# A change to a kernel

A Trainium2 kernel in Tile. Each change is traced through the code before it is run; then its result is given, and at the end why.

## The inputs

From the reference program:

~~~python
D_MODEL = 1024
BATCH = 1
SEQ = 1024
DEPTH = 2
A_HEAD_DIM = 64
A_HEADS = D_MODEL // A_HEAD_DIM
D_A = A_HEADS * A_HEAD_DIM
LORA_W = 64
LORA_A = 64
RWKV_GN_EPS = 64e-5
POOL_WINDOWS = (2, 4, 8, 16)
POOL_GROUPS = 4
D_B = 3 * D_MODEL // 4
POOL_CH = D_B // POOL_GROUPS
C_HEAD_DIM = 64
D_C = 3 * D_MODEL // 4
C_HEADS = D_C // C_HEAD_DIM
DILATION_GROUPS = ((128, 1), (512, 4), (2048, 16))
C_HEADS_PER_GROUP = C_HEADS // len(DILATION_GROUPS)
D_C_OUT = C_HEADS_PER_GROUP * C_HEAD_DIM
ROPE_THETA = 10000.0
Q_BLOCK = 128
N_SHIFT = 3 * D_A + 2 * LORA_W + 2 * LORA_A
SPLIT_SIZES = (N_SHIFT, D_A, D_B, D_B, D_C, D_C, D_C, D_C_OUT, D_MODEL, D_MODEL, D_MODEL)
N_IN = sum(SPLIT_SIZES)
DEEPNORM_ALPHA = (2 * DEPTH) ** 0.25
DEEPNORM_BETA = (8 * DEPTH) ** -0.25
LN_EPS = 1e-5
kernel_name = "hybrid_rwkv7_pool_dilated_attn_encoder"
_drawn_inputs = setup_inputs
def setup_inputs(seed: int = 0) -> dict:
    key = jax.random.key(seed)
    ks = jax.random.split(key, 24)
    f32 = jnp.float32
    L = DEPTH
    nrm = lambda kk, shape, s: jax.random.normal(kk, shape, f32) * s
    return {
        "x": nrm(ks[0], (BATCH, SEQ, D_MODEL), 1.0),
        "w_in": nrm(ks[1], (L, D_MODEL, N_IN), D_MODEL ** -0.5),
        "b_in": nrm(ks[2], (L, N_IN), 0.02),
        "rwkv_mu": jax.random.uniform(ks[3], (L, 2, N_SHIFT), f32, 0.0, 0.5),
        "rwkv_w0": jax.random.uniform(ks[4], (L, 2, D_A), f32, -6.0, 1.0),
        "rwkv_w_up": nrm(ks[5], (L, 2, LORA_W, D_A), 0.1),
        "rwkv_a0": nrm(ks[6], (L, 2, D_A), 0.5),
        "rwkv_a_up": nrm(ks[7], (L, 2, LORA_A, D_A), 0.1),
        "rwkv_k_k": 0.85 + nrm(ks[8], (L, D_A), 0.05),
        "rwkv_k_a": 1.0 + nrm(ks[9], (L, D_A), 0.05),
        "rwkv_r_k": nrm(ks[10], (L, A_HEADS, A_HEAD_DIM), 0.1),
        "rwkv_gn_g": 1.0 + nrm(ks[11], (L, D_A), 0.05),
        "rwkv_gn_b": nrm(ks[12], (L, D_A), 0.02),
        "pool_w": nrm(ks[13], (L, POOL_GROUPS, POOL_CH, POOL_CH), POOL_CH ** -0.5),
        "pool_b": nrm(ks[14], (L, D_B), 0.02),
        "pool_scale": 1.0 + nrm(ks[15], (L, D_B), 0.05),
        "proj_a": nrm(ks[16], (L, D_A, D_MODEL), DEEPNORM_BETA * D_A ** -0.5),
        "proj_b": nrm(ks[17], (L, D_B, D_MODEL), DEEPNORM_BETA * D_B ** -0.5),
        "proj_c": nrm(ks[18], (L, D_C_OUT, D_MODEL), DEEPNORM_BETA * D_C_OUT ** -0.5),
        "w_out": nrm(ks[19], (L, D_MODEL, D_MODEL), DEEPNORM_BETA * D_MODEL ** -0.5),
        "ln_g": 1.0 + nrm(ks[20], (L, D_MODEL), 0.05),
        "ln_b": nrm(ks[21], (L, D_MODEL), 0.02),
    }
def setup_inputs(seed=0):
    import zlib
    import numpy as np
    out = dict(_drawn_inputs(seed))
    spreads = {}
    factors = {'b_in': 8.0,
     'rwkv_w_up': 8.0,
     'rwkv_a0': 3.933,
     'rwkv_a_up': 3.141,
     'rwkv_k_k': 30.3,
     'rwkv_k_a': 8.0,
     'rwkv_r_k': 2.836,
     'rwkv_gn_g': 8.0,
     'rwkv_gn_b': 34.794,
     'pool_b': 8.0,
     'pool_scale': 8.0,
     'proj_c': 7.073}
    for name, (base, spread) in spreads.items():
        noise = np.random.default_rng([zlib.crc32(name.encode()), seed]).standard_normal(out[name].shape)
        drawn = base * np.exp(spread * noise) if base else spread * noise
        out[name] = __import__('jax').numpy.asarray(drawn.astype(out[name].dtype))
    for name, factor in factors.items():
        out[name] = (out[name] * factor).astype(out[name].dtype)
    return out
~~~

## The kernel

This version passes the check below. Parts that the changes do not touch are left out, as marked.

~~~python
from contextlib import ExitStack
import numpy as np
import concourse.bass as bass
import concourse.tile as tile
from concourse import mybir
from concourse._compat import with_exitstack
F32 = mybir.dt.float32
F32R = mybir.dt.float32r
F16 = mybir.dt.float16
AF = mybir.ActivationFunctionType
ALU = mybir.AluOpType
AX = mybir.AxisListType
PSUM = bass.MemoryType.PSUM
DRAM = bass.MemoryType.DRAM
DEPTH, S, D = 2, 1024, 1024
ZA, PB, ZB, QC, KC, VC, ZC, GA, GB, GC = 3328, 4352, 5120, 5888, 6656, 7424, 8192, 8448, 9472, 10496
CDEC = -0.5 * float(np.exp(-0.5))
ALPHA = float((2 * DEPTH) ** 0.25)
# ... lines 19 to 22 left out
for _n, _w in (("ident", 128), ("ones", 128), ("pedge", 102), ("mscf", 128), ("mscb", 128), ("scf", 256), ("scb", 256),
# ... lines 24 to 29 left out
def make_consts():
# ... lines 31 to 34 left out
    put("ident", np.eye(128, dtype=np.float32))
# ... lines 36 to 44 left out
    for nm, b in (("lvf", 0), ("lvb", 1)):
        ms = []
        for m in (1, 2, 4, 8, 16, 32):
            if b == 0:
                ms.append(((s // m) % 2 == 1) & (t // m == s // m - 1))
            else:
                ms.append(((s // m) % 2 == 0) & (t // m == s // m + 1))
# ... lines 52 to 70 left out
    j = np.arange(256)[None, :]
    for n, off in (("am0", 0), ("am1", 64), ("am2", 128)):
        put(n, np.where(np.abs(j - off - q) <= 64, 0, NEG).astype(np.float32))
    jj = np.arange(128)[None, :]
    put("am3", np.where(jj // 64 == q // 64, 0, NEG).astype(np.float32))
    inv = np.power(np.float32(10000.0), -np.arange(0, 64, 2, dtype=np.float32) / np.float32(64))
    ang = np.arange(1024, dtype=np.float32)[:, None] * inv[None, :].astype(np.float32)
    ang = np.concatenate([ang, ang], 1).T
    sg = np.where(np.arange(64) < 32, -1.0, 1.0).astype(np.float32)[:, None]
    put("cos", two(np.cos(ang)))
    put("sin", two(np.sin(ang) * sg))
# ... lines 82 to 87 stand in the diff
    def __init__(self, fn, steps, needs=(), gives=(), ring=None, chain=True, rows=0.5, side=()):
        self.fn, self.steps, self.needs, self.gives, self.ring, self.chain, self.rows = fn, steps, tuple(needs), tuple(gives), ring, chain, rows
        self.side = side
class Feed:
    def __init__(self, queues):
        self.q = [list(q) for q in queues]
        self.n = sum(t.count for q in self.q for t in q)
        self.th = []
        self.nxt = None
        self.tok = {}
    def work(self):
        return 640.0 * self.n
    def draw(self):
        live = [q for q in self.q if q]
        if not live:
            return None
        for q in live:
            if all(n in self.tok for n in q[0].needs):
# ... lines 106 to 108 left out
        return self.n
    def __getitem__(self, i):
        while len(self.th) <= i:
            if self.nxt is None:
                self.nxt = self.draw()
            self.th += self.nxt
            self.nxt = self.draw()
        return self.th[i]
class Sched:
    def __init__(self):
        self.clock = {"P": 0.0, "D": 0.0, "A": 0.0, "G": 0.0, "S": 0.0}
# ... lines 120 to 147 stand in the diff
        if feed:
            fi = len(streams)
            streams.append(feed)
# ... lines 151 to 164 stand in the diff
                    continue
                th = s[pos[i]]
                if any(n not in self.tok for n in th.needs):
                    continue
                r = rdy[i] if th.chain else 0.0
                for n in th.needs:
                    r = max(r, self.tok[n])
                e = th.steps[0][0] if th.steps else "P"
# ... lines 173 to 186 stand in the diff
                key = (max(0.0, st - now - 30.0) if st >= 0 else -1.0, i)
                if bk is None or key < bk:
                    best, bk = i, key
            if best < 0:
                raise RuntimeError("stuck: " + "; ".join(f"{s[p].fn.__qualname__} {[n for n in s[p].needs if n not in self.tok]}" for s, p in zip(streams, pos) if p < len(s)))
            th = streams[best][pos[best]]
# ... lines 193 to 199 stand in the diff
                LOG(th.fn, th.steps)
            th.fn()
            t = rdy[best] if th.chain else 0.0
            for n in th.needs:
                t = max(t, self.tok[n])
            if th.ring:
                t = max(t, self.rings[th.ring[0]][th.ring[1] - 1])
            p0 = None
            for e, ns in th.steps:
                t = max(t, ck[e])
                if e == "P" and p0 is None:
                    p0 = t
                t = self.pe(t, ns, th.rows) if e == "P" else t + ns
                ck[e] = t if e != "S" else t - 0.8 * ns
                t += HOP
            if LOG is not None:
                MODEL.append((p0, ck["P"]))
            for e, ns in th.side:
                ck[e] = max(ck[e], ck["P"]) + ns
            if th.ring:
                r = self.rings[th.ring[0]]
                for _ in range(th.ring[1]):
                    r.pop(0)
                    r.append(t)
            rdy[best] = max(rdy[best], t)
            for g in th.gives:
                self.tok[g] = t
# ... lines 227 to 231 left out
def trunk(ctx: ExitStack, tc: tile.TileContext, a: dict, out, dbg=None):
    nc = tc.nc
    dbg = dbg or {}
    gp = ctx.enter_context(tc.tile_pool(name="glob", bufs=1))
    wp = ctx.enter_context(tc.tile_pool(name="wts", bufs=2))
    pp = ctx.enter_context(tc.tile_pool(name="par", bufs=1))
    psd = ctx.enter_context(tc.tile_pool(name="psd", bufs=2, space=PSUM))
    psm = ctx.enter_context(tc.tile_pool(name="psm", bufs=2, space=PSUM))
    pst = ctx.enter_context(tc.tile_pool(name="pst", bufs=2, space=PSUM))
    pss = ctx.enter_context(tc.tile_pool(name="pss", bufs=1, space=PSUM))
    dr = ctx.enter_context(tc.tile_pool(name="scr", bufs=1, space=DRAM))
    tt = nc.vector.tensor_tensor
    stt = nc.vector.scalar_tensor_tensor
# ... lines 245 to 249 left out
        return cst[:, o:o + w]
    ident, ones = C("ident"), C("ones")
    eps = gp.tile([128, 4], F32, name="eps")
    nc.vector.memset(eps[:, 0:1], 1e-12)
    nc.vector.memset(eps[:, 1:2], 64e-5)
    nc.vector.memset(eps[:, 2:3], 1e-5)
    nc.vector.memset(eps[:, 3:4], 1.0)
    xh = gp.tile([128, 8, 1024], F32R, name="xh")
    xl = gp.tile([128, 8, 1024], F32R, name="xl")
    oa = dr.tile([1024, 1024], F32, name="oa")
# ... lines 260 to 282 stand in the diff
                 ("gnb", 8), ("pb", 6), ("psc", 6), ("lng", 8), ("lnb", 8)):
        PB_[n] = (_o, r)
        _o += r
    for n, r in (("bh", 90), ("c0", 26), ("w0h", 16), ("a0h", 16), ("ka5", 8), ("ka1", 8), ("gng4", 8), ("gnb4", 8), ("ps4", 6), ("pbs", 6)):
        PB_[n] = (_o, r)
        _o += r
    NCOL = _o
    pc = {}
    def load_params(l):
        t = pp.tile([128, NCOL], F32, tag="pc", name="pc")
        groups = [["b"], ["mu0", "mu1", "w0", "a0", "kk", "ka", "rk", "gng", "gnb"], ["pb", "psc", "lng", "lnb"]]
        rv = lambda ap: ap.rearrange("(r p) -> r p", p=128)
        zv = lambda ap: ap.rearrange("z (r p) -> (z r) p", p=128)
        src = {"b": rv(a["b_in"][l]), "mu0": rv(a["rwkv_mu"][l, 0]), "mu1": rv(a["rwkv_mu"][l, 1]),
# ... lines 297 to 299 left out
               "lng": rv(a["ln_g"][l]), "lnb": rv(a["ln_b"][l])}
        for g in groups:
            st = pp.tile([128, 128], F32, tag="pst", name="pst_")
            r0 = 0
            base = PB_[g[0]][0]
            for n in g:
                r = PB_[n][1]
                nc.sync.dma_start(out=st[r0:r0 + r, :], in_=src[n])
                r0 += r
            ps = psm.tile([128, 128], F32, tag="m", name="psp")
            nc.tensor.transpose(ps[:, 0:r0], st[0:r0, :], ident[0:r0, 0:r0])
            nc.vector.tensor_copy(t[:, base:base + r0], ps[:, 0:r0])
        def P(n, i=0, w=1):
            o, r = PB_[n]
            return t[:, o + i:o + i + w]
# ... lines 315 to 321 left out
        tt(out=all_("c0"), in0=all_("mu0"), in1=all_("mu1"), op=ALU.add)
        ts(out=all_("c0"), in0=all_("c0"), scalar1=-1.0, scalar2=1.0, op0=ALU.mult, op1=ALU.add)
        ts(out=all_("ka1"), in0=all_("ka"), scalar1=-0.5, scalar2=1.0, op0=ALU.mult, op1=ALU.add)
        tt(out=all_("pbs"), in0=all_("pb"), in1=all_("ps4"), op=ALU.mult)
        pc["P"] = P
    def xr(k, h):
        return xh[:, k, h * 512:(h + 1) * 512], xl[:, k, h * 512:(h + 1) * 512]
    class Dense:
# ... lines 330 to 334 left out
        def dma_to(self, i):
            while self.n_dma <= min(i, len(self.pieces) - 1):
                src, k0, n = self.pieces[self.n_dma]
                r = wp.tile([128, 4, 128], F32, tag="wr", name="wr", bufs=3)
# ... lines 339 to 344 left out
        def split_to(self, i):
            while self.n_split <= min(i, len(self.pieces) - 1):
# ... lines 347 to 349 left out
                hi = wp.tile([128, 4, 128], F32R, tag="wh", name="wh", bufs=2)
                lo = wp.tile([128, 4, 128], F32R, tag="wl", name="wl", bufs=2)
                nc.scalar.copy(hi[:, 0:n, :], r[:, 0:n, :])
                nc.gpsimd.tensor_tensor(out=lo[:, 0:n, :], in0=r[:, 0:n, :], in1=hi[:, 0:n, :], op=ALU.subtract)
                self.cur[self.n_split] = (hi, lo)
                self.n_split += 1
        def tile(self, *args, **kw):
            return self.lazy(*args, **kw).thunks()
        def lazy(self, src, nk, rhs, evac, halves=(0, 1), needs=(), **kw):
            b = Bag()
            b.needs, b.count = tuple(needs), nk * len(halves)
            b.thunks = lambda: self.make(src, nk, rhs, evac, halves, needs, **kw)
            return b
        def make(self, src, nk, rhs, evac, halves=(0, 1), needs=(), gives=(), ev=(("A", 570.0),)):
            ids = []
            for k0 in range(0, nk, 4):
                ids.append(len(self.pieces))
                self.pieces.append((src, k0, min(4, nk - k0)))
            st = {}
            out_ = []
            def mm(pi, kk, h):
                def fn():
                    if pi == 0 and kk == 0:
                        st[h] = psd.tile([128, 512], F32, tag="d", name="psdn")
                    if kk == 0 and h == halves[0]:
                        self.split_to(ids[pi])
                        self.dma_to(ids[pi] + 2)
                    if kk == 1 and h == halves[0]:
                        self.split_to(ids[pi] + 1)
                    hi, lo = self.cur[ids[pi]]
# ... lines 380 to 388 left out
            for pi in range(len(ids)):
                for h in halves:
                    for kk in range(min(4, nk - 4 * pi)):
                        last = 4 * pi + kk == nk - 1
# ... lines 393 to 398 left out
    dn = Dense()
    sc = Sched()
    def rwkv(l):
        P = pc["P"]
        w_in = a["w_in"][l]
        with ExitStack() as es:
            bp = es.enter_context(tc.tile_pool(name="rbig", bufs=1))
            rp = es.enter_context(tc.tile_pool(name="ring", bufs=2))
            dt_ = es.enter_context(tc.tile_pool(name="dtmp", bufs=1))
# ... lines 408 to 426 left out
            def raw_evac(col, key):
                def ev(h, ps):
                    if h == 0:
                        t = bp.tile([128, 1026], F32, tag="raw", name="raw", bufs=2)
                        nc.gpsimd.memset(t[:, 0:1], 0.0)
                        nc.gpsimd.memset(t[:, 1025:1026], 0.0)
                        J[key] = t
                    act(J[key][:, 1 + 512 * h:513 + 512 * h], ps, AF.Identity, bias=P("b", col))
# ... lines 435 to 460 left out
            def z_evac(j):
                col = 26 + j
                def ev(h, ps):
                    if h == 0:
                        J["sz", j] = bp.tile([128, 1024], F32, tag="sz", name="sz")
                    s = J["sz", j][:, 512 * h:512 * h + 512]
                    zb = bp.tile([128, 512], F32, tag="o1", name="zb", bufs=2)
                    act(s, ps, AF.Tanh, bias=P("bh", col), scale=0.5)
                    act(zb, ps, AF.Identity, bias=P("b", col))
                    stt(out=s, in0=s, scalar=1.0, in1=zb, op0=ALU.add, op1=ALU.mult)
                return ev
            def g_evac(j):
                col = GA // 128 + j
                def ev(h, ps):
                    t = bp.tile([128, 512], F32, tag="o1", name="gt", bufs=2)
                    act(t, ps, AF.Tanh, bias=P("bh", col), scale=0.5)
                    nc.gpsimd.dma_start(out=sga[j * 128:(j + 1) * 128, h * 512:(h + 1) * 512], in_=t)
# ... lines 478 to 481 left out
            def pair_uv(j):
                o = []
                def tr(gs, tg, par):
                    tiles = [2 * gs[0], 2 * gs[0] + 1, 2 * gs[1], 2 * gs[1] + 1]
                    def fn():
                        v = J["vt", j]
                        if par == 0:
                            J["uvps"] = ps = psm.tile([128, 4, 128], F32, tag="m", name="psv")
                            for i in range(4):
                                nc.tensor.transpose(ps[:, i, :], v[:, tiles[i] * 128:(tiles[i] + 1) * 128], ident)
                            for q in gs:
                                J["uv", j, q] = rp.tile([128, 4, 128], F32, tag=tg, name="uv", bufs=2)
                        ps = J["uvps"]
                        for qq in range(2):
                            nc.scalar.copy(J["uv", j, gs[qq]][64:128, par::2, :], ps[64 * par:64 * par + 64, 2 * qq:2 * qq + 2, :])
# ... lines 497 to 504 left out
            def pair_kk(j):
# ... lines 506 to 509 left out
                def f4(h):
                    def fn():
                        ps = psm.tile([128, 512], F32, tag="m", name="psk")
                        s = J["sq"][:, h * 512:(h + 1) * 512]
                        nc.tensor.matmul(ps, lhsT=ones, rhs=s, start=True, stop=True)
                        act(s, ps, AF.Ln, bias=eps[:, 0:1])
# ... lines 516 to 530 left out
                mr = mixes(("r", j), j, once(("rt", j), lambda: bp.tile([128, 1024], F32, tag="r", name="r")),
# ... lines 532 to 535 left out
            def pair_bonus(j):
# ... lines 537 to 541 left out
                def f2(h):
                    def fn():
                        ps = psm.tile([128, 512], F32, tag="m", name="psb")
                        sl = slice(h * 512, (h + 1) * 512)
                        nc.tensor.matmul(ps, lhsT=ones, rhs=J["rkk"][:, sl], start=True, stop=True)
                        stt(out=J["bv", j][:, sl], in0=ps, scalar=0.25, in1=J["vt", j][:, sl], op0=ALU.mult, op1=ALU.mult)
# ... lines 548 to 550 left out
            def prep(j, d, q):
# ... lines 552 to 554 left out
                Q = 4 * j + q
# ... lines 556 to 607 left out
                    def fn():
                        if h == 0:
                            J["sc", d, q % 2] = rp.tile([128, 4, 2, 128], F32, tag=f"sc{d}", name="sc")
                        sc = J["sc", d, q % 2]
                        ar, nk = J["ar", d, q % 2], J["nk", d, q % 2]
                        ps = psm.tile([128, 4, 128], F32, tag="m", name="pssc")
                        hs = slice(64 * h, 64 * h + 64)
                        for c in range(4):
                            nc.tensor.matmul(ps[:, c, :], lhsT=nk[hs, c].rearrange("p a t -> p (a t)"),
                                             rhs=ar[hs, c].rearrange("p a t -> p (a t)"), start=True, stop=True)
                        tt(out=sc[:, :, h, :], in0=ps, in1=bcm(msc[d], 4), op=ALU.mult)
# ... lines 619 to 651 left out
                    def fn():
                        ps = pst.tile([128, 4, 64], F32, tag="t", name="pst2")
                        mm8(ps, L["nh"], L["T"])
                        tt(out=L["X"], in0=ps, in1=bcm(lv[d][i], 4), op=ALU.mult)
# ... lines 656 to 660 left out
                    def fn():
                        if i < 5:
                            ps = pst.tile([128, 2, 4, 64], F32, tag="t", name="pst3")
                            mm8(ps[:, 0], L["U"], L["X"])
                            mm8(ps[:, 1], L["X"], L["U"])
                            p0, p1 = half(ps[:, 0], m, d), half(ps[:, 1], m, 1 - d)
                            t0, t1 = half(L["T"], m, d), half(L["U"], m, 1 - d)
                            tt(out=t0, in0=p0, in1=t0, op=ALU.add)
                            tt(out=t1, in0=p1, in1=t1, op=ALU.add)
                        else:
                            ps = pst.tile([128, 4, 64], F32, tag="t", name="pst3")
                            mm8(ps, L["U"], L["X"])
                            hs = slice(32 * d, 32 * d + 32)
                            tt(out=L["T"][:, :, hs], in0=ps[:, :, hs], in1=L["T"][:, :, hs], op=ALU.add)
# ... lines 675 to 707 left out
            def seq(j, d, q):
                o = []
                Q = 4 * j + q
# ... lines 711 to 722 left out
                            nc.tensor.matmul(p[0:64, 64 * h:64 * h + 64], lhsT=J["sc", d, b][64:128, c, h, 0:64],
                                             rhs=J["uv", j, gq][64:128, c, 64 * h:64 * h + 64], start=False, stop=True,
                                             skip_group_check=True)
# ... lines 726 to 730 left out
                            nc.tensor.matmul(p[0:64, 128 + 64 * h:192 + 64 * h], lhsT=J["sc", d, b][0:64, c, h, 0:64],
                                             rhs=st["rs"][:, 64 * h:64 * h + 64], start=False, stop=True, skip_group_check=True)
# ... lines 733 to 741 left out
                            nc.tensor.matmul(p[64:128, 64 * h:64 * h + 64], lhsT=J["sc", d, b][:, c, h, 64:128],
                                             rhs=J["uv", j, gq][:, c, 64 * h:64 * h + 64], start=False, stop=True, skip_group_check=True)
# ... lines 744 to 788 left out
                    def fn():
                        ps = psm.tile([128, 4, 128], F32, tag="m", name="psy")
                        for i in range(4):
                            nc.tensor.transpose(ps[:, i, :], J["y", j][:, 4 * g + i, :], ident)
                        o1 = bp.tile([128, 512], F32, tag="o1", name="o1", bufs=2)
                        sl = slice(512 * g, 512 * g + 512)
                        act(o1, ps.rearrange("p a b -> p (a b)"), AF.Identity, bias=P("gnb4", j), scale=P("gng4", j))
                        tt(out=o1, in0=o1, in1=J["bv", j][:, sl], op=ALU.add)
                        tt(out=o1, in0=o1, in1=J["sz", j][:, sl], op=ALU.mult)
                        nc.gpsimd.dma_start(out=oa[j * 128:(j + 1) * 128, sl], in_=o1)
# ... lines 799 to 831 left out
            for j in range(NJ):
                for q in range(4):
                    for d in range(2):
                        x_, y_, z_ = prep(j, d, q)
# ... lines 836 to 839 left out
            feed = Feed([dense, gates])
# ... lines 841 to 843 left out
        act(dst, ps, AF.Tanh, bias=pc["P"]("bh", col), scale=0.5)
        act(zb, ps, AF.Identity, bias=pc["P"]("b", col))
        stt(out=dst, in0=dst, scalar=1.0, in1=zb, op0=ALU.add, op1=ALU.mult)
    def attention(l, och, ocl):
        P = pc["P"]
        w_in = a["w_in"][l]
        with ExitStack() as es:
# ... lines 851 to 870 left out
            def qkv_evac(n, ct, col, dil):
                def ev(h, ps):
                    if h == 0:
                        J[n, ct] = a2.tile([128, 1024], F32, tag="raw" + n, name="raw" + n)
                    dst = J[n, ct].rearrange("p (r i) -> p i r", r=dil)[:, h * (512 // dil):(h + 1) * (512 // dil), :]
                    act(dst, ps.rearrange("p (i r) -> p i r", r=dil), AF.Identity, bias=P("b", col))
# ... lines 877 to 897 left out
            def vtrans(ct, slot, dil, prev):
                offs = VO if dil == 1 else list(range(0, 1024, 128))
                o = []
                for g0 in range(0, len(offs), 4):
                    def fn(g0=g0):
                        n = min(4, len(offs) - g0)
                        ps = psm.tile([128, 4, 128], F32, tag="m", name="psv")
                        for i in range(n):
                            nc.tensor.transpose(ps[:, i, :], J["v", ct][:, offs[g0 + i]:offs[g0 + i] + 128], ident)
                        nc.scalar.copy(vts[slot][:, g0:g0 + n, :, 0:64], ps[:, 0:n, :].rearrange("p n (h c) -> p n h c", h=2))
                    o.append(Th(fn, [("P", 428.0), ("A", 478.0)], needs=([("raw", "v", ct)] + prev) if g0 == 0 else (), ring=("m", 1),
                                gives=[("vt", ct)] if g0 + 4 >= len(offs) else ()))
# ... lines 910 to 927 left out
            def unit(ct, slot, h, u, spec, first, last):
# ... lines 929 to 932 left out
                hs = slice(64 * h, 64 * h + 64)
# ... lines 934 to 1010 left out
            dense, ro, vt, un, cb = [], [], [], [[], []], []
            for n, ct in enumerate(order):
                dil = DIL[ct // 2]
                prev = [("att", order[n - 2], h) for h in range(2)] if n >= 2 else []
                for nm, base in (("q", QC), ("k", KC), ("v", VC)):
                    col = base // 128 + ct
                    nd = prev if nm != "v" else ([("vt", order[n - 2])] if n >= 2 else [])
                    dense += dn.tile(w_in[:, col * 128:(col + 1) * 128], 8, xr, qkv_evac(nm, ct, col, dil), needs=nd, gives=[("raw", nm, ct)])
# ... lines 1019 to 1024 left out
            for i in range(2):
                col = ZC // 128 + i
                dense += dn.tile(w_in[:, col * 128:(col + 1) * 128], 8, xr, szc_evac(i), gives=[("szc", i)], ev=(("A", 1140.0), ("D", 600.0)))
            cbs = [combine(t) for t in range(8)]
            sc.run([ro, vt, un[0], un[1], cbs[0] + cbs[2] + cbs[4] + cbs[6], cbs[1] + cbs[3] + cbs[5] + cbs[7], dense])
    def pool(l, obh, obl):
        P = pc["P"]
        w_in = a["w_in"][l]
        with ExitStack() as es:
            bp = es.enter_context(tc.tile_pool(name="pbig", bufs=1))
            b2 = es.enter_context(tc.tile_pool(name="pring", bufs=2))
            edge = C("pedge").rearrange("p (i e) -> p i e", e=17)
            J = {}
            def p_evac(i):
                def ev(h, ps):
                    if h == 0:
                        J["p", i] = t = b2.tile([128, 1041], F32, tag="pt", name="pt")
                        nc.gpsimd.memset(t[:, 0:9], 0.0)
                        nc.gpsimd.memset(t[:, 1033:1041], 0.0)
                    act(J["p", i][:, 9 + 512 * h:521 + 512 * h], ps, AF.Identity, bias=P("b", PB // 128 + i))
                return ev
            def mixed(i):
                H = i // 3
                def f1():
                    t = b2.tile([128, 1041], F32, tag="cs", name="cs", bufs=1)
                    J["cs"] = t
                    nc.vector.tensor_tensor_scan(out=t, data0=eps[:, 3:4].to_broadcast([128, 1041]), data1=J["p", i], initial=0.0,
                                                 op0=ALU.mult, op1=ALU.add)
                def f2():
                    cs = J["cs"]
                    J["w"] = w = b2.tile([128, 1024], F32, tag="w", name="w", bufs=1)
                    parts = [(slice(0, 128), POOL_HALF[i * 128 // 192])] if i % 3 != 1 else \
                        [(slice(0, 64), POOL_HALF[2 * H]), (slice(64, 128), POOL_HALF[2 * H + 1])]
                    for s, hf in parts:
                        tt(out=w[s], in0=cs[s, 9 + hf:1033 + hf], in1=cs[s, 8 - hf:1032 - hf], op=ALU.subtract)
                    tt(out=w[:, 0:8], in0=w[:, 0:8], in1=edge[:, i, 0:8], op=ALU.mult)
                    tt(out=w[:, 1016:1024], in0=w[:, 1016:1024], in1=edge[:, i, 8:16], op=ALU.mult)
                def f3():
                    w = J["w"]
                    stt(out=w, in0=w, scalar=edge[:, i, 16:17], in1=J["p", i][:, 9:1033], op0=ALU.mult, op1=ALU.subtract)
                    if i % 3 == 0:
                        J["mh"] = bp.tile([128, 3, 1024], F32R, tag="mh", name="mh")
                        J["ml"] = bp.tile([128, 3, 1024], F32R, tag="ml", name="ml")
                    mh, ml = J["mh"][:, i % 3, :], J["ml"][:, i % 3, :]
                    nc.scalar.copy(mh, w)
                    tt(out=ml, in0=w, in1=mh, op=ALU.subtract)
                return [Th(f1, [("D", 1100.0)], needs=[("praw", i)] + ([("y", 2)] if i == 3 else [])), Th(f2, [("D", 1300.0 if i % 3 != 1 else 2400.0)]),
                        Th(f3, [("D", 1080.0), ("A", 950.0), ("D", 1080.0)], gives=[("mix", i)])]
            def wsrc(H, ot):
                w0, w1 = a["pool_w"][l, 2 * H], a["pool_w"][l, 2 * H + 1]
                def fill(r):
                    if ot == 0:
# ... lines 1077 to 1079 left out
                    elif ot == 1:
# ... lines 1081 to 1090 left out
            def z_evac(i):
                def ev(h, ps):
                    if h == 0:
                        J["sz", i] = b2.tile([128, 1024], F32, tag="sz", name="sz")
                    silu2(ps, ZB // 128 + i, J["sz", i][:, 512 * h:512 * h + 512], b2, "zb")
                return ev
            def y_evac(i):
                def ev(h, ps):
                    hs = slice(512 * h, 512 * h + 512)
                    y = b2.tile([128, 512], F32, tag="y", name="y")
                    act(y, ps, AF.Identity, scale=P("ps4", i), bias=P("pbs", i))
                    tt(out=y, in0=y, in1=J["sz", i][:, hs], op=ALU.mult)
                    nc.scalar.copy(obh[:, i, hs], y)
                    tt(out=obl[:, i, hs], in0=y, in1=obh[:, i, hs], op=ALU.subtract)
                return ev
            def mr(ot):
                ks = ((0, 1), (0, 1, 2), (1, 2))[ot]
                return lambda k, h: (J["mh"][:, ks[k], h * 512:(h + 1) * 512], J["ml"][:, ks[k], h * 512:(h + 1) * 512])
            dense, ew = [], []
            for H in range(2):
                for i in range(3 * H, 3 * H + 3):
                    nd = [("mix", i - 2)] if i >= 2 else []
                    dense += dn.tile(w_in[:, PB + i * 128:PB + (i + 1) * 128], 8, xr, p_evac(i), needs=nd, gives=[("praw", i)])
                    ew += mixed(i)
                for i in range(3 * H, 3 * H + 3):
                    dense += dn.tile(w_in[:, ZB + i * 128:ZB + (i + 1) * 128], 8, xr, z_evac(i), gives=[("zb", i)], ev=(("A", 1140.0), ("D", 600.0)))
                    nk = (2, 3, 2)[i % 3]
                    dense += dn.tile(wsrc(H, i % 3), nk, mr(i % 3), y_evac(i), needs=[("mix", 3 * H + 2)], gives=[("y", i)],
                                     ev=(("A", 500.0), ("D", 600.0), ("A", 500.0), ("D", 600.0)))
            sc.run([ew, dense])
    def proj_bc(l, obh, obl, och, ocl):
        with ExitStack() as es:
            b2 = es.enter_context(tc.tile_pool(name="qring", bufs=2))
            J = {}
            def rh(hi, lo):
                return lambda k, h: (hi[:, k, h * 512:(h + 1) * 512], lo[:, k, h * 512:(h + 1) * 512])
            def gate(br, d, h):
                g = b2.tile([128, 512], F32, tag="g", name="g", bufs=4)
                nc.sync.dma_start(out=g, in_=sga[br * 1024 + d * 128:br * 1024 + (d + 1) * 128, h * 512:(h + 1) * 512])
                return g
            def ev_b(d):
                def ev(h, ps):
                    J["m", h] = m = b2.tile([128, 512], F32, tag="m", name="m", bufs=4)
                    stt(out=m, in0=J["gb", d, h], scalar=1.0, in1=ps, op0=ALU.add, op1=ALU.mult)
                return ev
            def ev_c(d):
                def ev(h, ps):
# ... lines 1138 to 1145 stand in the diff
                def pre(d=d):
                    for h in range(2):
                        J["gb", d, h] = gate(1, d, h)
                        J["gc", d, h] = gate(2, d, h)
# ... lines 1150 to 1267 stand in the diff
        sc.tok.clear()
        rwkv(l)
        if "oa" in dbg:
            nc.sync.dma_start(out=dbg["oa"], in_=oa)
            return
        with tc.tile_pool(name="ocp", bufs=1) as op:
            och = op.tile([128, 2, 1024], F32R, name="och")
            ocl = op.tile([128, 2, 1024], F32R, name="ocl")
            attention(l, och, ocl)
            with tc.tile_pool(name="obp", bufs=1) as obp:
                obh = obp.tile([128, 6, 1024], F32R, name="obh")
                obl = obp.tile([128, 6, 1024], F32R, name="obl")
                pool(l, obh, obl)
                proj_bc(l, obh, obl, och, ocl)
        merge(l)
def kernel(**inputs):
# ... lines 1284 to 1291 left out
    out = nc.dram_tensor("out_0_dram", (1, S, D), F32, kind="ExternalOutput").ap()
# ... lines 1293 to 1299 left out
~~~

## The check

Each version is built for the chip and then run in the instruction-level simulator with its race detector on. The run must end, and the outputs must be finite and agree with the reference within bounds. A version can fail by a data race, a semaphore race, a deadlock, NaN or inf, wrong values, a read of memory that it has not written, or a refusal by the build. The simulator fills memory that was never written with NaN and refuses most reads of bytes that still belong to an earlier tile. Tile gives a tile its slot at its first write; tiles of one tag take their slots in the order in which the code first writes them, while other ready work may be reordered; a deadlock over slots is found when the kernel is built.

## Change 1, to the kernel above

~~~diff
--- before.py
+++ after.py
@@ -82,6 +82,8 @@
     return c
 HOP = 200.0
 TICK, NEED = 3413.0, 3060.0
+WIN, MARG, LOWM, COLDOK = 2400.0, 1.2, 1.0, 3060.0
+SLACK, RESERVE, LATE, BACK = 3000.0, 20000.0, 0.0, 900.0
 LOG = None
 class Th:
     __slots__ = ("fn", "steps", "needs", "gives", "ring", "chain", "rows", "side")
@@ -120,28 +122,26 @@
         self.tok = {}
         self.rings = {"m": [0.0, 0.0], "t": [0.0, 0.0], "d": [0.0, 0.0]}
         self.warm = False
-        self.tick = 0.0
-        self.cols = 0.0
-    def to(self, t):
-        while t >= self.tick + TICK:
-            self.warm = self.cols >= NEED
-            self.cols = 0.0
-            self.tick += TICK
+        self.hist = []
     def pe(self, start, ns, rows):
-        self.to(start)
-        t = start
-        left = ns
-        while left > 0:
-            self.to(t)
-            f = 1.0 if self.warm else 2.0
-            step = min(left * f, self.tick + TICK - t)
-            if step <= 0:
-                step = 1.0
-            self.cols += step / f * 2.4 * rows
-            t += step
-            left -= step / f
-        return t
-    def run(self, streams, feed=None, slack=3000.0, reserve=40000.0):
+        if not self.warm and self.cols(start - 2 * TICK, start) > 2 * COLDOK:
+            self.warm = True
+        elif self.warm and start > 4 * TICK and self.cols(start - TICK, start) < NEED * LOWM:
+            self.warm = False
+        f = 1.0 if self.warm else 2.0
+        self.hist.append((start, start + ns * f, 2.4 * rows / f))
+        if len(self.hist) > 400:
+            del self.hist[:300]
+        return start + ns * f
+    def cols(self, a, b):
+        s = 0.0
+        for x, y, r in reversed(self.hist):
+            if y <= a:
+                break
+            s += r * max(0.0, min(y, b) - max(x, a))
+        return s
+    def run(self, streams, feed=None, slack=None, reserve=None):
+        slack, reserve = slack or SLACK, reserve or RESERVE
         pe = lambda th: sum(ns for e, ns in th.steps if e == "P")
         streams = list(streams)
         fi = -1
@@ -151,14 +151,13 @@
             feed.tok = self.tok
         ftot = max(1.0, feed.work() - reserve) if feed else 1.0
         otot = max(1.0, sum(pe(t) for s in streams if s is not feed for t in s))
-        fdone = odone = 0.0
+        fdone = odone = lead = 0.0
         pos = [0] * len(streams)
         rdy = [0.0] * len(streams)
         left = sum(len(s) for s in streams)
         ck = self.clock
         while left:
             now = ck["P"]
-            self.to(now)
             best, bk = -1, None
             for i, s in enumerate(streams):
                 if pos[i] >= len(s):
@@ -173,14 +172,11 @@
                 if th.ring:
                     r = max(r, self.rings[th.ring[0]][th.ring[1] - 1])
                 if e == "P":
-                    st = max(now, r)
+                    st = max(now, r + LATE)
                 else:
-                    st = max(now, r - 300.0, ck[e] - 900.0)
+                    st = max(now, r - 300.0, ck[e] - BACK)
                 if i == fi:
-                    room = self.tick + TICK - now
-                    want = NEED * 1.12 - self.cols
-                    lead = fdone - ftot * odone / otot
-                    if want > room * 2.4 * (0.33 if self.warm else 0.0) and lead < 6 * slack:
+                    if st <= now + 50.0 and (not self.warm or self.cols(now - WIN, now) < NEED * WIN / TICK * MARG):
                         st = -1.0
                     elif lead > slack:
                         st = max(st, now + 0.25 * (lead - slack) + 400.0)
@@ -193,7 +189,9 @@
             pos[best] += 1
             if best == fi:
                 fdone += pe(th)
+                lead = min(lead + pe(th), 3 * slack)
             else:
+                lead -= pe(th) * max(0.0, ftot - fdone) / max(1.0, otot - odone)
                 odone += pe(th)
             left -= 1
             if LOG is not None:
@@ -260,23 +258,19 @@
     sga = dr.tile([3072, 1024], F32, name="sga")
     mbc = dr.tile([1024, 1024], F32, name="mbc")
     att = dr.tile([1024, 3, 4, 66], F32, name="att")
-    xf = dr.tile([1024, 1024], F32, name="xf")
+    xt = dr.tile([1024, 1024], F32, name="xt")
     def load_x():
         with tc.tile_pool(name="xin", bufs=2) as xp:
             for t in range(8):
-                xt = xp.tile([128, 1024], F32, tag="xt", name="xt")
-                nc.sync.dma_start(out=xt, in_=a["x"][0, t * 128:(t + 1) * 128, :])
+                xi = xp.tile([128, 1024], F32, tag="xi", name="xi")
+                nc.sync.dma_start(out=xi, in_=a["x"][0, t * 128:(t + 1) * 128, :])
                 for g in range(2):
                     ps = psm.tile([128, 4, 128], F32, tag="m", name="psx")
                     for k in range(4):
-                        nc.tensor.transpose(ps[:, k, :], xt[:, (4 * g + k) * 128:(4 * g + k + 1) * 128], ident)
+                        nc.tensor.transpose(ps[:, k, :], xi[:, (4 * g + k) * 128:(4 * g + k + 1) * 128], ident)
                     hi = xh[:, 4 * g:4 * g + 4, t * 128:(t + 1) * 128]
                     nc.scalar.copy(hi, ps)
                     tt(out=xl[:, 4 * g:4 * g + 4, t * 128:(t + 1) * 128], in0=ps, in1=hi, op=ALU.subtract)
-            for k in range(8):
-                xt = xp.tile([128, 1024], F32, tag="xt", name="xt")
-                nc.gpsimd.tensor_tensor(out=xt, in0=xh[:, k, :], in1=xl[:, k, :], op=ALU.add)
-                nc.gpsimd.dma_start(out=xf[k * 128:(k + 1) * 128, :], in_=xt)
     PB_ = {}
     _o = 0
     for n, r in (("b", 90), ("mu0", 26), ("mu1", 26), ("w0", 16), ("a0", 16), ("kk", 8), ("ka", 8), ("rk", 8), ("gng", 8),
@@ -1138,8 +1132,8 @@
                     m = J["m", h]
                     t = b2.tile([128, 512], F32, tag="t", name="t")
                     stt(out=t, in0=J["gc", d, h], scalar=1.0, in1=ps, op0=ALU.add, op1=ALU.mult)
-                    nc.gpsimd.tensor_tensor(out=m, in0=m, in1=t, op=ALU.add)
-                    nc.gpsimd.dma_start(out=mbc[d * 128:(d + 1) * 128, h * 512:(h + 1) * 512], in_=m)
+                    tt(out=m, in0=m, in1=t, op=ALU.add)
+                    nc.sync.dma_start(out=mbc[d * 128:(d + 1) * 128, h * 512:(h + 1) * 512], in_=m)
                 return ev
             dense = []
             for d in range(8):
@@ -1150,118 +1144,118 @@
                 dense += [Th(pre, [], chain=False)]
                 cs = slice(d * 128, (d + 1) * 128)
                 dense += dn.tile(a["proj_b"][l][:, cs], 6, rh(obh, obl), ev_b(d), ev=(("D", 600.0),))
-                dense += dn.tile(a["proj_c"][l][:, cs], 2, rh(och, ocl), ev_c(d), ev=(("D", 600.0),))
+                dense += dn.tile(a["proj_c"][l][:, cs], 2, rh(och, ocl), ev_c(d), ev=(("D", 1200.0),))
             load = []
             for k in range(8):
                 def fn(k=k):
                     t = b2.tile([128, 1024], F32, tag="oa", name="oat")
                     nc.sync.dma_start(out=t, in_=oa[k * 128:(k + 1) * 128, :])
                     nc.scalar.copy(xh[:, k, :], t)
-                    nc.gpsimd.tensor_tensor(out=xl[:, k, :], in0=t, in1=xh[:, k, :], op=ALU.subtract)
-                load += [Th(fn, [("S", 3000.0), ("A", 950.0), ("G", 2400.0)])]
+                    tt(out=xl[:, k, :], in0=t, in1=xh[:, k, :], op=ALU.subtract)
+                load += [Th(fn, [("S", 3000.0), ("A", 950.0), ("D", 1140.0)])]
             sc.run([load, dense])
     def merge(l):
-        P = pc["P"]
         last = l == DEPTH - 1
         with ExitStack() as es:
             bp = es.enter_context(tc.tile_pool(name="mbig", bufs=1))
             b2 = es.enter_context(tc.tile_pool(name="mring", bufs=2))
-            mh = bp.tile([128, 8, 1024], F32R, name="mh")
-            ml = bp.tile([128, 8, 1024], F32R, name="ml")
-            s = [bp.tile([128, 8, 512], F32, name=f"s{h}") for h in range(2)]
-            on = bp.tile([128, 128], F32, name="on")
-            nc.vector.memset(on, 1.0 / 1024)
+            mh = bp.tile([128, 8, 512], F32R, name="mh")
+            ml = bp.tile([128, 8, 512], F32R, name="ml")
+            wh = bp.tile([128, 8, 1024], F32R, name="woh")
+            wl = bp.tile([128, 8, 1024], F32R, name="wol")
+            gb = bp.tile([128, 2, 1024], F32, name="gb")
+            nc.sync.dma_start(out=gb[:, 0, :], in_=a["ln_g"][l].partition_broadcast(128))
+            nc.sync.dma_start(out=gb[:, 1, :], in_=a["ln_b"][l].partition_broadcast(128))
+            xres = a["x"][0] if l == 0 else xt
             J = {}
             def ld(src, d, h, tag):
-                t = b2.tile([128, 512], F32, tag="g" if tag == "g" else "b", name=tag, bufs=4)
+                t = b2.tile([128, 512], F32, tag=tag, name=tag)
                 nc.sync.dma_start(out=t, in_=src[d * 128:(d + 1) * 128, h * 512:(h + 1) * 512])
                 J[tag, d, h] = t
             def ev_a(d):
                 def ev(h, ps):
-                    hs = slice(512 * h, 512 * h + 512)
                     m = J["g", d, h]
                     stt(out=m, in0=m, scalar=1.0, in1=ps, op0=ALU.add, op1=ALU.mult)
                     tt(out=m, in0=m, in1=J["b", d, h], op=ALU.add)
-                    nc.scalar.copy(mh[:, d, hs], m)
-                    nc.gpsimd.tensor_tensor(out=ml[:, d, hs], in0=m, in1=mh[:, d, hs], op=ALU.subtract)
+                    nc.scalar.copy(mh[:, d, :], m)
+                    tt(out=ml[:, d, :], in0=m, in1=mh[:, d, :], op=ALU.subtract)
                 return ev
-            def ev_o(e):
-                def ev(h, ps):
-                    stt(out=s[h][:, e, :], in0=J["x", e, h], scalar=ALPHA, in1=ps, op0=ALU.mult, op1=ALU.add)
-                    if e == 1:
-                        J["acc", h] = c = b2.tile([128, 512], F32, tag="acc", name="acc")
-                        nc.gpsimd.tensor_tensor(out=c, in0=s[h][:, 0, :], in1=s[h][:, 1, :], op=ALU.add)
-                    elif e > 1:
-                        nc.gpsimd.tensor_tensor(out=J["acc", h], in0=J["acc", h], in1=s[h][:, e, :], op=ALU.add)
-                return ev
-            def mr(k, h):
-                return mh[:, k, h * 512:(h + 1) * 512], ml[:, k, h * 512:(h + 1) * 512]
-            def norm(h):
+            def wo(k):
+                def fn():
+                    t = b2.tile([128, 1024], F32, tag="s", name="wor", bufs=3)
+                    nc.sync.dma_start(out=t, in_=a["w_out"][l][k * 128:(k + 1) * 128, :])
+                    nc.scalar.copy(wh[:, k, :], t)
+                    tt(out=wl[:, k, :], in0=t, in1=wh[:, k, :], op=ALU.subtract)
+                return fn
+            def token(t):
                 L = {}
                 o = []
-                def mean():
-                    L["m"] = ps = psm.tile([128, 512], F32, tag="m", name="psmean")
-                    nc.tensor.matmul(ps, lhsT=on, rhs=J["acc", h], start=True, stop=True)
-                def centre(e):
+                ts_ = slice(128 * (t % 4), 128 * (t % 4) + 128)
+                def mm(k, n):
                     def fn():
-                        tt(out=s[h][:, e, :], in0=s[h][:, e, :], in1=L["m"], op=ALU.subtract)
-                        q = b2.tile([128, 512], F32, tag="q", name="q")
-                        act(q, s[h][:, e, :], AF.Square)
-                        if e == 0:
-                            L["q0"] = q
-                        elif e == 1:
-                            nc.gpsimd.tensor_tensor(out=J["acc", h], in0=L["q0"], in1=q, op=ALU.add)
-                        else:
-                            nc.gpsimd.tensor_tensor(out=J["acc", h], in0=J["acc", h], in1=q, op=ALU.add)
+                        if k == 0:
+                            L[n] = psd.tile([128, 512], F32, tag="d", name="pso")
+                        if k == 0 and n == 0:
+                            L["s"] = b2.tile([128, 1024], F32, tag="s", name="s", bufs=3)
+                            nc.sync.dma_start(out=L["s"], in_=xres[128 * t:128 * t + 128, :])
+                        ps, ns = L[n], slice(512 * n, 512 * n + 512)
+                        nc.tensor.matmul(ps, lhsT=mh[:, k, ts_], rhs=wh[:, k, ns], start=(k == 0), stop=False)
+                        nc.tensor.matmul(ps, lhsT=mh[:, k, ts_], rhs=wl[:, k, ns], start=False, stop=False)
+                        nc.tensor.matmul(ps, lhsT=ml[:, k, ts_], rhs=wh[:, k, ns], start=False, stop=(k == 7))
+                        if k == 7:
+                            s = L["s"]
+                            stt(out=s[:, ns], in0=s[:, ns], scalar=ALPHA, in1=ps, op0=ALU.mult, op1=ALU.add)
+                            if n == 0:
+                                L["st"] = b2.tile([128, 2, 6], F32, tag="st", name="st")
+                            nc.vector.bn_stats(out=L["st"][:, n, :], in_=s[:, ns])
                     return fn
-                def var():
-                    ps = psm.tile([128, 512], F32, tag="m", name="psvar")
-                    nc.tensor.matmul(ps, lhsT=on, rhs=J["acc", h], start=True, stop=True)
-                    L["v"] = v = b2.tile([128, 512], F32, tag="v", name="v", bufs=1)
-                    L["r"] = r = b2.tile([128, 512], F32, tag="r", name="r", bufs=1)
-                    nc.vector.tensor_scalar(out=v, in0=ps, scalar1=1e-5, scalar2=None, op0=ALU.add)
-                    act(r, v, AF.Ln)
-                    act(r, r, AF.Exp, scale=-0.5)
-                    tt(out=v, in0=v, in1=r, op=ALU.mult)
-                    stt(out=v, in0=v, scalar=-0.5, in1=r, op0=ALU.mult, op1=ALU.mult)
-                    stt(out=r, in0=v, scalar=1.5, in1=r, op0=ALU.add, op1=ALU.mult)
-                def out1(e):
+                def stat():
+                    L["v"] = v = b2.tile([128, 5], F32, tag="v", name="v")
+                    nc.vector.bn_aggr(out=v[:, 0:2], in_=L["st"].rearrange("p n c -> p (n c)"))
+                    nc.vector.tensor_scalar(out=v[:, 1:2], in0=v[:, 1:2], scalar1=1e-5, scalar2=None, op0=ALU.add)
+                    act(v[:, 2:3], v[:, 1:2], AF.Ln)
+                    act(v[:, 2:3], v[:, 2:3], AF.Exp, scale=-0.5)
+                    tt(out=v[:, 3:4], in0=v[:, 1:2], in1=v[:, 2:3], op=ALU.mult)
+                    stt(out=v[:, 3:4], in0=v[:, 3:4], scalar=-0.5, in1=v[:, 2:3], op0=ALU.mult, op1=ALU.mult)
+                    stt(out=v[:, 4:5], in0=v[:, 3:4], scalar=1.5, in1=v[:, 2:3], op0=ALU.add, op1=ALU.mult)
+                def norm():
+                    s, v = L["s"], L["v"]
+                    nc.vector.tensor_scalar(out=s, in0=s, scalar1=v[:, 0:1], scalar2=v[:, 4:5], op0=ALU.subtract, op1=ALU.mult)
+                    for n in range(2):
+                        ns = slice(512 * n, 512 * n + 512)
+                        tt(out=s[:, ns], in0=s[:, ns], in1=gb[:, 0, ns], op=ALU.mult)
+                        nc.gpsimd.tensor_tensor(out=s[:, ns], in0=s[:, ns], in1=gb[:, 1, ns], op=ALU.add)
+                    nc.sync.dma_start(out=out[0, 128 * t:128 * t + 128, :] if last else xt[128 * t:128 * t + 128, :], in_=s)
+                def back(g):
                     def fn():
-                        se = s[h][:, e, :]
-                        hs = slice(512 * h, 512 * h + 512)
-                        tt(out=se, in0=se, in1=L["r"], op=ALU.mult)
-                        act(se, se, AF.Identity, scale=P("lng", e), bias=P("lnb", e))
-                        if not last:
-                            nc.scalar.copy(xh[:, e, hs], se)
-                            tt(out=xl[:, e, hs], in0=se, in1=xh[:, e, hs], op=ALU.subtract)
-                            nc.gpsimd.dma_start(out=xf[e * 128:(e + 1) * 128, hs], in_=se)
+                        ps = psm.tile([128, 4, 128], F32, tag="m", name="psx")
+                        for k in range(4):
+                            nc.tensor.transpose(ps[:, k, :], L["s"][:, (4 * g + k) * 128:(4 * g + k + 1) * 128], ident)
+                        hi = xh[:, 4 * g:4 * g + 4, t * 128:(t + 1) * 128]
+                        nc.scalar.copy(hi, ps)
+                        tt(out=xl[:, 4 * g:4 * g + 4, t * 128:(t + 1) * 128], in0=ps, in1=hi, op=ALU.subtract)
                     return fn
-                def out2(i, g):
-                    def fn():
-                        ps = psm.tile([128, 4, 128], F32, tag="m", name="pso")
-                        for k in range(4):
-                            nc.tensor.transpose(ps[:, k, :], s[h][:, 4 * g + k, 128 * i:128 * i + 128], ident)
-                        t = b2.tile([128, 512], F32, tag="q", name="ot")
-                        nc.scalar.copy(t, ps.rearrange("p k c -> p (k c)"))
-                        nc.sync.dma_start(out=out[0, 512 * h + 128 * i:512 * h + 128 * i + 128, 512 * g:512 * g + 512], in_=t)
-                    return fn
-                o.append(Th(mean, [("P", 860.0)], needs=[("s", h)], ring=("m", 1)))
-                o += [Th(centre(e), [("D", 600.0), ("A", 500.0), ("G", 1200.0)], chain=False) for e in range(8)]
-                o.append(Th(var, [("P", 860.0), ("D", 350.0), ("A", 1000.0), ("D", 1200.0)], ring=("m", 1)))
-                o += [Th(out1(e), [("D", 600.0), ("A", 500.0), ("A", 500.0), ("D", 600.0)], chain=False) for e in range(8)]
-                if last:
-                    o += [Th(out2(i, g), [("P", 428.0), ("A", 500.0)], ring=("m", 1)) for g in range(2) for i in range(4)]
-                return o
-            dense = []
-            for d in range(8):
-                dense += [Th(lambda d=d: [ld(sga, d, h, "g") for h in range(2)] + [ld(mbc, d, h, "b") for h in range(2)], [], chain=False)]
-                dense += dn.tile(a["proj_a"][l][:, d * 128:(d + 1) * 128], 8, xr, ev_a(d), ev=(("D", 1200.0), ("A", 500.0), ("G", 1200.0)))
+                d = []
+                for n in range(2):
+                    for k in range(8):
+                        d.append(Th(mm(k, n), [("P", 640.0)] + ([("D", 1200.0)] if k == 7 else []), rows=1.0, chain=False,
+                                    needs=[("wo", k)] if t == 0 else (), gives=[("tok", t)] if k == 7 and n == 1 else ()))
+                o.append(Th(stat, [("D", 200.0), ("A", 2900.0), ("D", 200.0)], needs=[("tok", t)]))
+                o.append(Th(norm, [("D", 1900.0), ("G", 1225.0)]))
+                if not last:
+                    o += [Th(back(g), [("P", 428.0), ("A", 480.0), ("D", 602.0)], ring=("m", 1)) for g in range(2)]
+                return d, o
+            dense, ln = [], []
             for h in range(2):
-                for e in range(8):
-                    dense += [Th(lambda e=e, h=h: ld(xf, e, h, "x"), [], chain=False)]
-                    dense += dn.tile(a["w_out"][l][:, e * 128:(e + 1) * 128], 8, mr, ev_o(e), halves=(h,), gives=[("s", h)] if e == 7 else (),
-                                     ev=(("D", 600.0), ("G", 1200.0)))
-            sc.run([norm(0) + norm(1), dense])
+                for d in range(8):
+                    dense += [Th(lambda d=d, h=h: (ld(sga, d, h, "g"), ld(mbc, d, h, "b")), [], chain=False)]
+                    dense += dn.tile(a["proj_a"][l][:, d * 128:(d + 1) * 128], 8, xr, ev_a(d), halves=(h,), ev=(("D", 1200.0), ("A", 500.0), ("D", 600.0)))
+                for t in range(4 * h, 4 * h + 4):
+                    x_, y_ = token(t)
+                    dense += x_
+                    ln += y_
+            wos = [Th(wo(k), [("S", 3000.0), ("A", 950.0), ("D", 1140.0)], gives=[("wo", k)], chain=False) for k in range(8)]
+            sc.run([ln, wos, dense])
     load_x()
     for l in range(dbg.get("layers", DEPTH)):
         load_params(l)
~~~

### Trace

1. The hunks, in order.
- Constants `WIN, MARG, LOWM, COLDOK, SLACK, RESERVE, LATE, BACK` are added.
- `Sched` drops `tick`, `cols` and `to`; it gains `hist`, a `cols()` method and a new `pe`.
- `run` takes its defaults from globals, carries `lead`, and no longer calls `self.to(now)`.
- DRAM tile `xf` becomes `xt`; the `load_x` tile is renamed `xi` (tag "xi"), and the loop that filled `xf` goes.
- `proj_bc`: three GpSimd operations move to DVE, and the `mbc` store moves to the sync queue.
- `merge` is rewritten: `mh/ml` are [128,8,512], `wh/wl` [128,8,1024], `gb` [128,2,1024]; tags "g", "b", "s", "st", "v"; PSUM tags "d" and "m". It is token-major, using `bn_stats`.

2. Scheduler. Is a removed name still used? The printed uses of `self.to` and `self.tick` were in `pe`, in `run` before the loop body and in the feed branch; all are replaced. `self.cols` was a float attribute and is now only a method, since `self.cols = 0.0` is gone. `lead` starts at 0.0 in `fdone = odone = lead = 0.0`, before its first read. Divisions use `max(1.0, ...)`. The clock only picks among threads whose needs are met (`if any(n not in self.tok ...): continue`), so it changes emission order but not legality by token. A held-back feed only gets a larger key; it stays a candidate, so "stuck" cannot come from it.

3. Does the new order break the rwkv feed's tiles? Feed pieces are emitted once their `needs` hold, and tiles such as "sz" and "o1" are shared with the pair work. The needs on the gates and the `sc.run` call there are left out, so this stays a small residual.

4. `load_x`. `xi` is written by DMA, transposed into `ps`, then copied to `hi`, with `xl = ps - hi`. DVE has one PSUM input in that `tt`. The removed loop produced only `xf`. Is `xf` read anywhere now? Its printed reader, `ld(xf, e, h, "x")`, is removed; the layer-0 residual is `a["x"][0]`.

5. `proj_bc`. `tt(out=m, in0=m, in1=t)` and `tt(out=xl..., in0=t, in1=xh...)` take SBUF tensors starting at partition 0 on all sides, so the start quadrants agree. The F32R output from DVE matches the `ml` write in `mixed`. `mbc` is a Tile DRAM tile, so the later `ld(mbc, ...)` read waits on the store's semaphore; queue order is not relied upon. The Trainium skill's DMA page says two DMAs through one engine are unordered and the completion semaphore is needed; Tile generates that wait from the tracked tile.

6. Space in `merge`. Old pool: 32+32+16+16+0.5 KiB, plus g 8, b 8, acc 4, q 4, v 2, r 2 = 124.5 KiB = 127488 bytes. New: 16+16+32+32+8 = 104 KiB, plus g 4, b 4, s 12 = 124 KiB = 126976 bytes. "st" (48 bytes) and "v" (20 bytes), two slots each, add at most 512 even at 128 bytes a slot: 127488. No growth, so this closes.

7. `mh` reuse. `dense` is one in-order stream: 8 proj_a tiles with `halves=(0,)`, tokens 0–3, 8 proj_a tiles with `halves=(1,)`, tokens 4–7. `ev_a` for h=1 overwrites `mh[:, d, :]` after tokens 0–3 were emitted, so Tile records a write after those reads. Token 5 takes `t % 4 = 1`, columns 128–255 of the second half: global token 640. Correct.

8. `xh` holds attention output for proj_a, and `back` overwrites it. Does `back(0..3)` destroy input still needed? It writes columns `t*128`, 0–511. The h=1 proj_a reads `xr(k, 1)`, columns 512–1023. `back(4)` needs `("tok", 4)`, which follows every h=1 proj_a. Closed by the stream order.

9. `w_out` orientation. The output wanted is token × feature: lhsT = `mh[:, k, ts_]` (feature × token), rhs = `wh[:, k, ns]` (feature × output), giving [128 tokens, 512]. One bank per `psd` tile, `start` only at k=0, `stop` on the third product of k=7. n=0 finishes all eight k before n=1 starts, and each has its own tile from two slots, so no group clears another's bits.

10. Are `wh[:, k]` and `wl[:, k]` emitted before they are read? Token 0 has `needs=[("wo", k)]` for both n; later tokens follow token 0 in the stream. The tokens are cleared by `sc.tok.clear()` each layer, so token 0 of layer 1 waits for that layer's own loads.

11. Slots of "s", three. Wor 0–7 share the tag with token tiles. The wos stream is index 1 and dense index 2; a wo occupies the model's S clock about 600 ns each, so all eight are emitted in roughly 5 µs, while the first half of proj_a is 64 thunks of 640 ns, about 41 µs. The wor tiles are thus first written before token 0's `s`, and each is released by its ACT copy and DVE subtract, which wait for nothing later.
Token 3 needs token 0's slot. Token 0's chain is about 3.9 µs (stat), 3.5 µs (norm) and 2 × 2.1 µs (back), about 11.6 µs; token 3 starts about 20 µs after token 0 ends. Norm(0), whose store frees the slot, is emitted well before token 3's load, so the sync queue does not hold that load ahead of the store. Token 4 follows another 41 µs of proj_a. Token 7 takes token 4's slot on the same timing.

12. "st" has two slots: token 2's `bn_stats` needs stat(0), whose `bn_aggr` depends only on token 0. "v": stat(2) needs norm(0), earlier in the same `ln` stream. "m" is used only by `back`, each freed by its own two reads. No cycle. "g" and "b", two slots each, cycle with d: the h=0 or h=1 tile is freed by its own `ev_a`.

13. Weight pieces: `dn.tile` appends in list order, h=0 d=0..7 then h=1 d=0..7, and they run in that order. The prefetch across the tokens holds at most the next pieces in "wr", "wh" and "wl", which no token uses.

14. Statistics. `bn_stats` covers 512 elements per half into `st[:, n, :]`; `bn_aggr` takes both six-value records, flattened to 12, into `v[:, 0:2]`. The input is contiguous and fully written. The Trainium skill does not describe these two operations; equal 512-element halves make their merge plain. Column 1 becomes var + 1e-5, column 2 exp(-0.5 ln), column 3 -0.5·v·r², column 4 (1.5 + that)·r: one Newton step for rsqrt. Every column is written before it is read. Pointer scalars `v[:, 0:1]` and `v[:, 4:5]` are both F32, as the skill's VectorE page requires of two in one instruction. The same page warns of stale same-engine reads of a [P,1] scalar; Tile tracks that dependency and emits the wait.

15. Affine and store. `gb` row 0 is g and row 1 is b, broadcast along partitions from DRAM; a repeated source is allowed. The GpSimd add has SBUF operands only. The store goes to `xt` at layer 0 and `out` at layer 1. Layer 1 reads `xt[128*t...]`, all eight blocks written in layer 0. `back` transposes `L["s"]` after norm, and the eight blocks with g=0,1 give feature-major `xh`. `ALPHA` scales the token-major residual, matching the old formula.

16. Forecast. No fault was found. The riskiest new access is the "s" tag shared by weight staging and residual tiles, closed by the early wos emission and by `norm` being emitted before the load three tokens later. Residual doubt lies in the left-out feed gates under the new emission order, and in the builder's acceptance of the flattened `bn_aggr` input. A pass is expected.

Verdict before the run: it passes the check (chance of passing: 87 in 100).

### Result

The version passed the check.

## Why change 1 passed

A near version deadlocked:

~~~text
DeadlockException: Deadlock detected!
Tile s_30240 (needed by I-30241, InstDMACopy from kernel.py::1200) is waiting for a slot of tag 's' (without tag= or offset=, a tile's tag is its name) of pool 'mring' (bufs=3); all of that tag's slots are held by s_30055, s_30112, s_30183.
Tile psdn_30300 (needed by I-30303, InstMatmult from kernel.py::377) is waiting for a slot of tag 'd' of pool 'psd' (bufs=2); all of that tag's slots are held by pso_30239, pso_30269.
If the tiles on a line above must be live at the same time, raise bufs= for their tag or give some of them another tag.
  line 1287, in kernel: with tile.TileContext(nc) as tc:
~~~

From that version to this one:

~~~diff
--- before.py
+++ after.py
@@ -1244,5 +1244,5 @@
                 o.append(Th(norm, [("D", 1900.0), ("G", 1225.0)]))
                 if not last:
-                    o += [Th(back(g), [("P", 428.0), ("A", 480.0), ("D", 602.0)], ring=("m", 1), needs=[("tok", 4 * (t // 4) + 3)] if g == 0 else ()) for g in range(2)]
+                    o += [Th(back(g), [("P", 428.0), ("A", 480.0), ("D", 602.0)], ring=("m", 1)) for g in range(2)]
                 return d, o
             dense, ln = [], []
~~~

The place most able to break is the three-slot tag "s". Token t+3's residual load, `nc.sync.dma_start(out=L["s"], in_=xres[...])`, needs the slot of token t, which at layer 0 is freed only after both `back(g)` transposes, not only after the store in `norm`.

In the near version `back` carried `needs=[("tok", 4 * (t // 4) + 3)]`, so token 0's transposes were emitted after token 3's matmuls. The message shows the waits: `s_30240` finds its slots held by `s_30055`, `s_30112`, `s_30183`. `pso_30239` and `pso_30269` cannot be evacuated, because their `stt` reads the missing tile, and so `psdn_30300` waits too. These are likely token 3 and the next proj_a tile.

Here the line has only `ring=("m", 1)`. `back` follows `stat`, whose need is `("tok", t)`, and `ln` is the first stream, so it wins ties. By the printed step costs token 0's chain is 11.6 µs against 20.5 µs for tokens 1 and 2; that margin comes from the scheduler's model, not from a token. The longer wait was not needed for `xh`: `back(0)` to `back(3)` write columns 0–511, while the later proj_a half reads 512–1023.

The deciding rule, from the message and the code: where each engine issues its instructions in the order written, a slot's last reader must not be emitted on its engine behind work that waits, directly or through other work, for that slot.

On a chip. No chip run of this version is shown, and a pass in the simulator leaves that open.

The trace in hindsight. The forecast was right. Step 11 decided it, by timing token 0's stat, norm and both `back` calls (3.9 + 3.5 + 4.2 = 11.6 µs) against token 3, 20.5 µs later; step 8 cleared `xh`.

Step 11 is false in "Norm(0), whose store frees the slot": at layer 0 the transposes in `back` read `L["s"]` after it. Step 16 repeats this in "closed by the early wos emission and by `norm` being emitted before the load". Step 1 is false in "three GpSimd operations move to DVE": in `proj_bc` two do. Step 8 is false in "`xh` holds attention output for proj_a": `xh` holds `oa`, which `rwkv` stores, while `attention` gets `och` and `ocl`; the column argument of that step does not depend on it.

Step 3 left the feed's unseen lines open, and step 13 relied on left-out lines of `Dense`. The result settles for the simulator the feed order and the `bn_aggr` input.

To carry over. When ring-slotted tiles are read by a thread in another stream, find each tile's last reader and check that no need of that reader lies behind the allocation that reuses its slot.
